# A change to a kernel

A Trainium2 kernel in raw Bass. Each change is traced through the code before it is run; then its result is given, and at the end why.

## The inputs

From the reference program:

~~~python
D_MODEL = 1024
BATCH = 1
SEQ = 256
DEPTH = 2
DEC_BATCH = 1
DEC_SEQ = 1024
PAST_LEN = 128
HEAD_DIM = 64
D_MIX = D_MODEL
D_DIL = 3 * D_MIX // 8
D_NA = D_MIX // 4
D_CONV = D_MIX - D_DIL - D_NA
N_DIL_HEADS = D_DIL // HEAD_DIM
N_NA_HEADS = D_NA // HEAD_DIM
D_IN = 3 * D_MIX
CONV_WIDTH = 3
DIL_BRANCHES = ((128, 1), (512, 4), (2048, 16))
DIL_BLOCK = 128
GRID_W = 64
NA_ROWS = 8
NA_COLS = 16
NA_COL_BLOCK = 16
NA_KEY_COLS = 32
ROPE_THETA = 10000.0
D_FF = -(-8 * D_MODEL // (3 * 256)) * 256
RMS_EPS = 1e-6
kernel_name = 'hybrid_bidir_conv_dilated_natten_encoder'
_drawn_inputs = setup_inputs
def setup_inputs(seed: int = 0) -> dict:
    key = jax.random.key(seed)
    ks = jax.random.split(key, 14)
    nrm = lambda k, shape, scale: jax.random.normal(k, shape, jnp.float32) * scale
    gain = lambda k: 1.0 + 0.05 * jax.random.normal(k, (DEPTH, D_MODEL), jnp.float32)
    return {
        'x_prompt': nrm(ks[0], (BATCH, SEQ, D_MODEL), 1.0),
        'x_sample': nrm(ks[1], (DEC_BATCH, DEC_SEQ, D_MODEL), 1.0),
        'g_pre_mix': gain(ks[2]),
        'w_in': nrm(ks[3], (DEPTH, D_MODEL, D_IN), D_MODEL ** -0.5),
        'conv_w': nrm(ks[4], (DEPTH, CONV_WIDTH, D_CONV), CONV_WIDTH ** -0.5),
        'rpb': nrm(ks[5], (DEPTH, N_NA_HEADS, 2 * NA_ROWS - 1, 2 * NA_COLS - 1), 0.2),
        'w_out': nrm(ks[6], (DEPTH, D_MIX, D_MODEL), D_MIX ** -0.5),
        'g_post_mix': gain(ks[7]),
        'g_pre_ffn': gain(ks[8]),
        'w_gate': nrm(ks[9], (DEPTH, D_MODEL, D_FF), D_MODEL ** -0.5),
        'w_up': nrm(ks[10], (DEPTH, D_MODEL, D_FF), D_MODEL ** -0.5),
        'w_down': nrm(ks[11], (DEPTH, D_FF, D_MODEL), D_FF ** -0.5),
        'g_post_ffn': gain(ks[12]),
    }
def setup_inputs(seed=0):
    import zlib
    import numpy as np
    out = dict(_drawn_inputs(seed))
    spreads = {}
    factors = {}
    for name, (base, spread) in spreads.items():
        noise = np.random.default_rng([zlib.crc32(name.encode()), seed]).standard_normal(out[name].shape)
        drawn = base * np.exp(spread * noise) if base else spread * noise
        out[name] = __import__('jax').numpy.asarray(drawn.astype(out[name].dtype))
    for name, factor in factors.items():
        out[name] = (out[name] * factor).astype(out[name].dtype)
    return out
~~~

## The kernel

This version passes the check below. Parts that the changes do not touch are left out, as marked.

~~~python
from contextlib import ExitStack
import numpy as np
import concourse.bass as bass
from concourse import mybir
F32 = mybir.dt.float32
F32R = mybir.dt.float32r
ALU = mybir.AluOpType
ACT = mybir.ActivationFunctionType
P = 128
DEPTH = 2
D = 1024
KT = D // P
S_SAMPLE, S_PROMPT = 1024, 256
T = S_SAMPLE + S_PROMPT
CHUNKS = ((0, 512), (512, 512), (1024, 256))
NCH = len(CHUNKS)
# ... lines 17 to 19 left out
D_IN = 3 * D
# ... lines 21 to 46 left out
SUM_BANK = 7
# ... lines 48 to 59 left out
class Numbered(dict):
    def __init__(self, keys):
        super().__init__()
        for key in keys:
            assert key not in self, key
            self[key] = len(self) + 1
        self.made = 0
    def step(self, key):
        self.made += 1
        assert self[key] == self.made, (key, self[key], self.made)
        return 1
# ... lines 71 to 80 left out
for L in range(DEPTH):
# ... lines 82 to 97 left out
SPLIT = Numbered(WEIGHTS)
# ... lines 99 to 109 left out
def gate_up(L, s, c=None):
# ... lines 111 to 116 left out
def last_stage(L):
    first = first_block(L + 1) if L + 1 < DEPTH else []
# ... lines 119 to 121 left out
def groups():
    order = first_block(0)
    for L in range(DEPTH):
# ... lines 125 to 136 left out
GROUP = Numbered(groups())
# ... lines 138 to 142 left out
YO_DONE = Numbered(OUT)
ACC_DONE = Numbered(DN)
FC = [(L, f, c) for L, kind, f, c in GU if kind == "u"]
GATES = [(L, f, c) for L, kind, f, c in GU if kind == "g"]
GATE, SIG, SGR = Numbered(GATES), Numbered(GATES), Numbered(GATES)
HID, HID_HI, HID_LO = Numbered(FC), Numbered(FC), Numbered(FC)
def drains():
    order = []
    for L in range(DEPTH):
# ... lines 152 to 156 left out
DRAIN = Numbered(drains())
ROPED = [g for g in DRAIN if g[1] in "kq" and g[2] in DIL]
SWAP, SINE, ROPE = Numbered(ROPED), Numbered(ROPED), Numbered(ROPED)
def splits():
    order = []
    for L in range(DEPTH):
# ... lines 163 to 167 left out
    return order
STACK_HI, STACK_LO = Numbered(splits()), Numbered(splits())
EVENTS = [(-1, "x", c) for c in range(NCH)]
for L in range(DEPTH):
    for ph in range(2):
        e = 2 * L + ph
        if e < 2 * DEPTH - 1:
            order = ("y0", "y1", "x0", "y2", "x1", "x2") if ph else ("y0", "x0", "y1", "y2", "x1", "x2")
# ... lines 176 to 182 stand in the diff
    return same[at - 1] if at else None
def between(first, second):
    order = []
    for item, n in first:
        order.append(item)
        for _ in range(n):
            order.append(second.pop(0))
    return order + second
# ... lines 191 to 194 left out
def squares():
    order = sum((eight(-1, "x", c) for c in range(NCH)), [])
    for L in range(DEPTH):
# ... lines 198 to 203 left out
        if L + 1 < DEPTH:
# ... lines 205 to 208 left out
SQUARE = Numbered(squares())
ON_VECTOR = [(2 * L + 1, "x", 0) for L in range(DEPTH - 1)]
ADD = Numbered([q for q in SQUARE if q[3] and q[:3] not in ON_VECTOR])
ADD_V = Numbered([q for q in SQUARE if q[3] and q[:3] in ON_VECTOR])
Z_STEPS = [q for q in SQUARE if q[1] == "x" and q[0] >= 0]
Z_LAST = [(2 * DEPTH - 1, "x", c, k) for c in range(NCH) for k in range(KT)]
Z_HALF = Numbered(Z_STEPS + Z_LAST)
Z = Numbered(Z_STEPS + Z_LAST)
XHI = Numbered([q for q in SQUARE if q[1] == "x"])
XLO = Numbered([q for q in SQUARE if q[1] == "x"])
TP_BASE = [0]
for nb in range(DEPTH * BLOCKS):
    TP_BASE.append(TP_BASE[-1] + quad_starts(units_of(nb % BLOCKS))[-1])
MIXED = Numbered([(L, c, n) for L in range(DEPTH) for c in range(NCH) for n in range(len(MIXED_PIECES))])
# ... lines 223 to 239 left out
def build(nc, xt, w_in, w_out, w_gate, w_up, w_down, gains, conv_w, rpb, tables, small, mixed,
          parked, out):
    with ExitStack() as ctx:
        at = [SCRATCH]
        def place(name, shape, dt=F32, offset=None):
            size = int(np.prod(shape[1:])) * 4
            if offset is None:
                offset, at[0] = at[0], at[0] + (size + 31) // 32 * 32
            assert offset + size <= TOP, (name, offset + size)
            return nc.alloc_sbuf_tensor_at(name, shape, dt, offset=offset)
        XH = [place(f"XH{c}", [P, KT, n], F32R) for c, (t0, n) in enumerate(CHUNKS)]
        x_at = at[0]
        XL = [place(f"XL{c}", [P, KT, n], F32R) for c, (t0, n) in enumerate(CHUNKS)]
        X = [place(f"X{c}", [P, KT, n], offset=x_at + KT * t0 * 4) for c, (t0, n) in enumerate(CHUNKS)]
        RS = place("RS", [P, T])
        w_at = at[0]
        at[0] += 5 * 8192
        EYE = place("EYE", [P, 2 * P + GRID_W])
# ... lines 258 to 264 stand in the diff
                [base + o for o in (91136, 57344, 65536, 73728, 32768)]
        WH = [place(f"WH{s}", [P, KT, P], F32R, offset=o) for s, o in enumerate(slots)]
        WL = [place(f"WL{s}", [P, KT, P], F32R, offset=o + 4096) for s, o in enumerate(slots)]
        RAW = [place(f"RAW{s}", [P, KT, P], offset=o + 4096) for s, o in enumerate(slots)]
        QS = [place(f"QS{h}", [P, T], F32R, offset=base + 5120 * h) for h in range(2)]
        KH = [place(f"KH{h}", [P, T], F32R, offset=base + 10240 + 5120 * h) for h in range(2)]
        KL = [place(f"KL{h}", [P, T], F32R, offset=base + 20480 + 5120 * h) for h in range(2)]
        V = place("V", [P, TILES, 2, P], F32R, offset=base + 30720)
        PR = place("PR", [P, 2, 1024], offset=base + 40960)
        pt = (w_at + 4 * 8192, base + 49152)
        PTH = [place(f"PTH{i}", [P, 2, 4, P], F32R, offset=o) for i, o in enumerate(pt)]
        PTL = [place(f"PTL{i}", [P, 2, 4, P], F32R, offset=o + 4096) for i, o in enumerate(pt)]
        TA = place("TA", [P, T + 4], offset=base + 57344)
        TB = place("TB", [P, T + 4], offset=base + 62496)
        TC = place("TC", [P, T + 4], offset=base + 67648)
        YB = place("YB", [P, T], offset=base + 72800)
        TAB = place("TAB", [P, 2 * T + 1920], offset=base + 77920)
        COS, SIN, LOG = TAB[:, 0:T], TAB[:, T:2 * T], TAB[:, 2 * T:]
        EB = place("EB", [P, 2, 14, GRID_W], offset=base + 77920)
        IB = place("IB", [P, 2, 10, GRID_W], offset=base + 85088)
        STAT = place("STAT", [P, 16], offset=base + 95840)
        NM, SM, RC, CW = STAT[:, 0:4], STAT[:, 4:8], STAT[:, 8:12], STAT[:, 12:15]
        OT = place("OT", [P, 2, HD], offset=base + 95904)
        YN = place("YN", [P, 2, P], offset=base + 96416)
        YO = [place(f"YO{c}", [P, KT, CHUNKS[c][1]], offset=base + o)
              for c, o in enumerate((0, 16384, 82944))]
        ACC = [place(f"ACC{c}", [P, KT, n], offset=base + KT * t0 * 4) for c, (t0, n) in enumerate(CHUNKS)]
        SQ = {k: place(f"SQ{k}", [P, 2, 512], offset=base + o) for k, o in (("y", 40960), ("x", 45056))}
        SS2 = place("SS2", [P, 256], offset=base + 81920)
        SS = {k: place(f"SS{k}", [P, 512], offset=base + o) for k, o in (("y", 49152), ("x", 51200))}
        RT = [place(f"RT{i}", [P, 512], offset=base + 53248 + 2048 * i) for i in range(2)]
        HH = [place(f"HH{t}", [P, T], F32R, offset=base + 57344 + 5120 * t) for t in range(2)]
        HL = [place(f"HL{t}", [P, T], F32R, offset=base + 67584 + 5120 * t) for t in range(2)]
        HF = [place(f"HF{t}", [P, T], offset=base + 67584 + 5120 * t) for t in range(2)]
        SG = place("SG", [P, T], offset=base + 77824)
        PS = ctx.enter_context(nc.psum_tensor("PS", [P, 8, 512], F32))
        def sem(name):
            return ctx.enter_context(nc.semaphore(name))
# ... lines 303 to 338 left out
        s_recip = sem("recip")
# ... lines 340 to 352 left out
        s_sig = sem("sig")
        s_sgr = sem("sgr")
        s_h = sem("h")
        s_hh = sem("hh")
        s_hl = sem("hl")
        s_acc = sem("acc")
        s_sq = sem("sq")
# ... lines 360 to 366 stand in the diff
        s_zh = sem("zh")
        s_z = sem("z")
        s_xh = sem("xh")
        s_xl = sem("xl")
        def final(unit):
            L, kind, i = unit
            return GROUP[(L, "d", i // 2, 2, KT - 1)] if kind == "d" else GROUP[unit + (2,)]
# ... lines 374 to 387 left out
        def span(c):
            return slice(CHUNKS[c][0], CHUNKS[c][0] + CHUNKS[c][1])
        block = ctx.enter_context(nc.Block())
        @block.sync
        def _(sp):
# ... lines 393 to 408 left out
            def chunk_of(flat, c):
                t0, n = CHUNKS[c]
# ... lines 411 to 421 left out
            def store(e, c):
                sp.wait_ge(s_z, Z[e, "x", c, KT - 1])
                dst = chunk_of(out if e == 2 * DEPTH - 1 else parked[e % 2], c)
# ... lines 425 to 430 left out
            def biases(L, j):
                sp.wait_ge(s_masked, NU * (BLOCKS * L + 3 + j))
                for half in range(2):
                    rows = slice(1, 15) if half == 0 else slice(0, 14)
                    for h in range(2):
                        sp.dma_start(EB[64 * half:64 * half + 64, h, :, :], rpb[L, 2 * j + h, :, rows, :]) \
# ... lines 437 to 451 left out
            for L in range(DEPTH):
# ... lines 453 to 470 left out
                for c, (t0, n) in enumerate(CHUNKS):
# ... lines 472 to 505 left out
                if L + 1 < DEPTH:
# ... lines 507 to 522 left out
            for c in range(NCH):
                sp.wait_ge(s_zst[c], 16 * 2 * DEPTH)
        @block.gpsimd
        def _(pool):
# ... lines 527 to 530 left out
                                        ALU.subtract).then_inc(s_lo, 1)
            def add(e, kind, c, k):
                if k == 0:
                    return
                n = CHUNKS[c][1]
                pool.wait_ge(s_sq, SQUARE[e, kind, c, k])
                if k > 1:
                    pool.wait_ge(s_add, ADD[e, kind, c, k - 1])
# ... lines 539 to 544 stand in the diff
                    .then_inc(s_sgr, SGR.step((L, f, c)))
            def gate_conv(L, j):
                for t0, n, o in CONV_PARTS:
                    pool.wait_ge(s_drained, DRAIN[L, "h", j, 2])
                    pool.wait_ge(s_edge, 3 * (3 * L + j + 1))
                    nc.gpsimd.tensor_tensor(TC[:, o:o + n], TA[:, t0:t0 + n], TB[:, t0:t0 + n],
                                            ALU.mult).then_inc(s_gated, 1)
            def convolved(L, j):
                for t0, n, o in CONV_PARTS:
                    pool.wait_ge(s_drained, DRAIN[L, "b", j, 2])
                    pool.wait_ge(s_tap, 3 * (3 * L + j + 1))
                    nc.gpsimd.tensor_tensor(TB[:, t0:t0 + n], TB[:, t0:t0 + n],
                                            TA[:, o - 1:o - 1 + n], ALU.mult).then_inc(s_convolved, 1)
            def mixed_low(L, c, m):
                b0, b1 = MIXED_PIECES[m]
                pool.wait_ge(s_mhi, MIXED[L, c, m])
                nc.gpsimd.tensor_tensor(XL[c][:, b0:b1, :], X[c][:, b0:b1, :],
                                        XH[c][:, b0:b1, :].bitcast(F32), ALU.subtract) \
# ... lines 563 to 571 stand in the diff
                for b in DIL:
                    if b:
                        low((L, "h", b))
                    low((L, "b", b))
                    low((L, "k", b + 1))
                    low((L, "q", b + 1))
                    gate_conv(L, b)
                    low((L, "v", b + 1))
# ... lines 580 to 585 left out
                for c, unit in ((0, 4), (1, 5), (2, None)):
                    for m in range(4):
                        mixed_low(L, c, m)
                    if unit:
                        low((L, "o", unit))
                low((L, "o", 6))
                low((L, "o", 7))
                e = 2 * L
# ... lines 594 to 599 stand in the diff
                            new += 1
                        if c == 1 and i == 7:
                            low((L, "g", 0))
# ... lines 603 to 618 stand in the diff
                        low((L, "u", f))
                    for c in range(NCH):
                        scaled_gate(L, 2 * s, c)
                    low((L, "d", 2 * s))
                    low((L, "d", 2 * s + 1))
                    for c in range(NCH):
                        scaled_gate(L, 2 * s + 1, c)
                f = 2 * END
                e = 2 * L + 1
                for i in (f, f + 1):
                    low((L, "g", i))
                    low((L, "u", i))
                scaled_gate(L, f, 0)
                scaled_gate(L, f + 1, 0)
                low((L, "d", f))
                low((L, "d", f + 1))
# ... lines 635 to 658 stand in the diff
                s = SLOT[unit]
                act.wait_ge(s_load[s], LOADED[unit])
                nc.scalar.activation(WH[s][:, :, :], RAW[s][:, :, :], ACT.Copy) \
                    .then_inc(s_hi, SPLIT.step(unit))
            def square(src, e, kind, c, k):
                n = CHUNKS[c][1]
                if k == 0:
                    before = earlier((e, kind, c))
                    if sums(e, kind, c) is SS2:
                        act.wait_ge(*added(KT - 1, e, kind, c - 1))
                    elif before:
                        act.wait_ge(s_sumd, SUMMED[before])
                    dst = sums(e, kind, c)[:, 0:n]
                else:
                    if k >= 3:
# ... lines 674 to 684 stand in the diff
                if kind == "y" and c == 2:
                    act.wait_ge(s_z, Z[e, "x", 0, KT - 1])
                dst = RT[c % 2][:, 0:n] if kind == "y" else RS[:, span(c)]
                nc.scalar.activation(dst, PS[:, SUM_BANK, 0:n], ACT.Copy) \
                    .then_inc(s_rstd, RSTD.step((e, kind, c)))
            def new_high(e, c, k):
                act.wait_ge(s_z, Z[e, "x", c, k])
                nc.scalar.activation(XH[c][:, k, :], stream(e)[c][:, k, :], ACT.Copy, scale=next_gain(e, k)) \
                    .then_inc(s_xh, XHI.step((e, "x", c, k)))
            def square_new(e, c, k):
                square(stream(e)[c][:, k, :], e, "x", c, k)
            def first_high(c, k):
                act.wait_ge(s_xin[k // 2 if c == 0 else 3 + c], 16)
                nc.scalar.activation(XH[c][:, k, :], ACC[c][:, k, :], ACT.Copy,
                                     scale=next_gain(-1, k)).then_inc(s_xh, XHI.step((-1, "x", c, k)))
            def swap(L, part, b, c):
# ... lines 701 to 703 left out
                ps = PS[:, bank_of(L, part, b, c), 0:CHUNKS[c][1]]
# ... lines 705 to 713 left out
            def split_k(L, b, c):
# ... lines 715 to 719 left out
                for h in range(2):
                    own = TB[64 * h:64 * h + 64, span(c)]
                    for half in (h, 1 - h):
                        ins = nc.scalar.activation(KH[h][64 * half:64 * half + 64, span(c)], own, ACT.Copy)
# ... lines 724 to 729 left out
            def split_v(nb, parts):
                for g in parts:
                    bank, a, n = VBANKS[g]
                    act.wait_ge(s_vt, 3 * nb + g + 1)
                    ps = PS[:, bank, 0:n * P].rearrange("p (t h d) -> p t h d", h=2, d=HD)
                    nc.scalar.activation(V[:, a:a + n, :, 0:HD], ps, ACT.Copy).then_inc(s_vh, 1)
            def attention(L, b, beside):
# ... lines 737 to 739 left out
                def exp(u):
                    i, h, k0, nkt = units[u]
                    act.wait_ge(s_masked, first + u + 1)
                    nc.scalar.activation(PR[:, u % 2, 0:nkt * P], PR[:, u % 2, 0:nkt * P], ACT.Exp,
                                         scale=-1.0, bias=NM[:, u % 4:u % 4 + 1],
                                         accum_out=SM[:, u % 4:u % 4 + 1]).then_inc(s_exped, 1)
                def o_low(u):
# ... lines 747 to 750 left out
                    nc.scalar.activation(OT[:, u % 2, :], PS[:, banks[u % 2], HD:P],
                                         ACT.Copy, scale=RC[:, u % 4:u % 4 + 1]).then_inc(s_o_tmp, 1)
                def y_block(i):
                    act.wait_ge(s_yt, TILES * nb + i + 1)
                    ps = PS[:, banks[1], 0:P]
                    if b == LAST:
                        c = min(i // 4, 2)
                        at = i * P - CHUNKS[c][0]
# ... lines 759 to 764 left out
                for u in range(NU + 2):
                    if u < NU:
                        for g, (a, n) in enumerate(quads(units[u][3])):
# ... lines 768 to 770 left out
                            nc.scalar.activation(
                                PTH[u % 2][:, g, 0:n, :].rearrange("p t q -> p (t q)"),
                                PS[:, 4 + g, 0:n * P], ACT.Copy).then_inc(s_pth, 1)
# ... lines 774 to 791 left out
            def out_drain(L, c, i):
                e, n = 2 * L, CHUNKS[c][1]
                ps = PS[:, OUT_BANK(c, i), 0:n]
# ... lines 795 to 801 left out
            def hidden_high(L, f, c):
                act.wait_ge(s_h, HID[L, f, c])
                nc.scalar.activation(HH[f % 2][:, span(c)], HF[f % 2][:, span(c)], ACT.Copy) \
                    .then_inc(s_hh, HID_HI.step((L, f, c)))
# ... lines 806 to 810 left out
            high((0, "k", 0))
            for k in range(KT):
                first_high(0, k)
                if k in (3, 5):
                    high((0, "q" if k == 3 else "v", 0))
            for c in (1, 2):
                for k in range(KT):
                    first_high(c, k)
# ... lines 819 to 827 stand in the diff
            high((0, "h", 0))
            for L in range(DEPTH):
                e = 2 * L - 1
# ... lines 831 to 837 stand in the diff
                split_k(L, 0, 0)
                split_q(L, 0, 0)
                swap(L, "k", 0, 2)
                swap(L, "q", 0, 2)
                for c in (1, 2):
                    split_k(L, 0, c)
                    split_q(L, 0, c)
# ... lines 845 to 884 left out
                    if b != LAST:
                        store_block(L, b)
                high((L, "o", 6))
                high((L, "o", 7))
                e = 2 * L
                for c in range(NCH):
                    new = squared = 0
# ... lines 892 to 898 stand in the diff
                            new += 1
                        for _ in range(SQUARE_PACE[i] if c == 1 else 0):
                            square_new(e, 0, squared)
                            squared += 1
# ... lines 903 to 916 stand in the diff
                    square_new(e, 1, k)
# ... lines 918 to 933 stand in the diff
                    silu(L, f, 2)
                    hidden_high(L, f, 2)
                for s in range(1, END):
                    for f in (2 * s, 2 * s + 1):
                        high((L, "g", f))
                        high((L, "u", f))
                    for f in (2 * s, 2 * s + 1):
# ... lines 941 to 945 left out
                        for c in range(NCH):
                            hidden_high(L, f, c)
                f = 2 * END
                e = 2 * L + 1
                more_layers = L + 1 < DEPTH
# ... lines 951 to 953 left out
                silu(L, f, 0)
                hidden_high(L, f, 0)
                silu(L, f + 1, 0)
                high((L, "d", f))
                high((L, "d", f + 1))
                hidden_high(L, f + 1, 0)
                silu(L, f, 1)
# ... lines 961 to 967 stand in the diff
                silu(L, f + 1, 1)
                for k in range(2, 3) if more_layers else ():
                    new_high(e, 0, k)
                hidden_high(L, f + 1, 1)
                silu(L, f, 2)
                for k in range(KT):
                    square_acc(L, 1, k)
                    if more_layers and k in (1, 3, 5):
                        new_high(e, 0, 3 + k // 2)
                if more_layers:
# ... lines 978 to 984 stand in the diff
                hidden_high(L, f + 1, 2)
                if more_layers:
                    for k in range(KT):
# ... lines 988 to 994 stand in the diff
                    for k in range(4):
                        square_acc(L, 2, k)
                    new_high(e, 1, 4)
                    for k in range(4, KT):
# ... lines 999 to 1025 stand in the diff
                if k > 1:
                    dve.wait_ge(s_addv, ADD_V[e, kind, c, k - 1])
                nc.vector.tensor_tensor(SS[kind][:, 0:n], SS[kind][:, 0:n], SQ[kind][:, k % 2, 0:n],
                                        ALU.add).then_inc(s_addv, ADD_V.step((e, kind, c, k)))
            def step(e, c, k):
                Y = stream(e)[c]
                if k == 0:
                    dve.wait_ge(s_rstd, RSTD[e, "y", c])
                    dve.wait_ge(s_res[c], 16 * (e + 1))
                    if e % 2 == 0:
                        dve.wait_ge(s_yo, YO_DONE[e // 2, "o", KT - 1, c])
                if k < KT:
                    key, z = (e, "x", c, k), Y[:, k, :]
                    nc.vector.scalar_tensor_tensor(z, z, post_gain(e, k), RT[c % 2][:, 0:CHUNKS[c][1]],
                                                   ALU.mult, ALU.mult).then_inc(s_zh, Z_HALF.step(key))
                    dve.wait_ge(s_zh, Z_HALF[key])
                    nc.vector.tensor_tensor(z, z, X[c][:, k, :], ALU.add).then_inc(s_z, Z.step(key))
                if k and e < 2 * DEPTH - 1:
                    key = (e, "x", c, k - 1)
                    dve.wait_ge(s_xh, XHI[key])
                    nc.vector.scalar_tensor_tensor(XL[c][:, k - 1, :], Y[:, k - 1, :], next_gain(e, k - 1),
                                                   XH[c][:, k - 1, :].bitcast(F32), ALU.mult,
                                                   ALU.subtract).then_inc(s_xl, XLO.step(key))
# ... lines 1049 to 1055 left out
            def norm_tables(L, c):
                if c == 0:
                    dve.wait_ge(s_tab, 16 * (L + 1))
                dve.wait_ge(s_rstd, RSTD[2 * L - 1, "x", c])
# ... lines 1060 to 1062 left out
            def drain(L, part, b, c):
# ... lines 1064 to 1079 left out
                ps = PS[:, bank_of(*key), 0:CHUNKS[c][1]]
# ... lines 1081 to 1086 left out
            def rope(L, part, b, c):
# ... lines 1088 to 1099 left out
                nc.vector.tensor_tensor(Z, Z, turned, ALU.add).then_inc(s_rope, ROPE.step(key))
            def low_k(L, b, c):
                dve.wait_ge(s_stack_hi, STACK_HI[L, "k", b, c])
                for h in range(2):
                    own = slice(64 * h, 64 * h + 64)
                    for half in (h, 1 - h):
                        ins = nc.vector.tensor_tensor(KL[h][64 * half:64 * half + 64, span(c)],
# ... lines 1107 to 1116 left out
            def split_v(nb):
                for g, (bank, a, n) in enumerate(VBANKS):
                    dve.wait_ge(s_vh, 3 * nb + g + 1)
                    ps = PS[:, bank, 0:n * P].rearrange("p (t h d) -> p t h d", h=2, d=HD)
                    nc.vector.tensor_tensor(V[:, a:a + n, :, HD:P], ps, V[:, a:a + n, :, 0:HD].bitcast(F32),
                                            ALU.subtract).then_inc(s_vl, 1)
            def attention(L, b, table, beside=None):
# ... lines 1124 to 1126 left out
                def mask(u):
# ... lines 1128 to 1132 left out
                    ps = PS[:, 2 * (u % 2):2 * (u % 2) + 2, :].rearrange("p b n -> p (b n)")
                    nc.vector.tensor_tensor_reduce(PR[:, u % 2, 0:nkt * P], ps[:, 0:nkt * P],
                                                   table(i, h, nkt), -1.0, 3e38, ALU.add, ALU.min,
                                                   NM[:, u % 4:u % 4 + 1]).then_inc(s_masked, 1)
                def normalise(u):
# ... lines 1138 to 1141 left out
                    nc.vector.scalar_tensor_tensor(YN[:, i % 2, h * HD:h * HD + HD],
                                                   PS[:, banks[u % 2], 0:HD],
                                                   RC[:, u % 4:u % 4 + 1], OT[:, u % 2, :],
                                                   ALU.mult, ALU.add).then_inc(s_y, 1)
                def y_low(i):
                    c = min(i // 4, 2)
                    at = i * P - CHUNKS[c][0]
                    dve.wait_ge(s_yb, TILES * nb + i + 1)
                    nc.vector.tensor_tensor(XL[c][:, LAST, at:at + P], PS[:, banks[1], 0:P],
# ... lines 1151 to 1155 left out
                for u in range(NU + 2):
                    if beside is not None:
                        beside(u)
                    if u < NU:
                        for g, (a, n) in enumerate(quads(units[u][3])):
                            dve.wait_ge(s_pth, tp + starts[u] + g + 1)
                            high = PTH[u % 2][:, g, 0:n, :].rearrange("p t q -> p (t q)")
                            nc.vector.tensor_tensor(
                                PTL[u % 2][:, g, 0:n, :].rearrange("p t q -> p (t q)"),
                                PS[:, 4 + g, 0:n * P], high.bitcast(F32), ALU.subtract) \
# ... lines 1166 to 1168 left out
                    if u < NU:
                        dve.wait_ge(s_exped, first + u + 1)
                        nc.vector.reciprocal(RC[:, u % 4:u % 4 + 1], SM[:, u % 4:u % 4 + 1]) \
# ... lines 1172 to 1185 left out
            def gate(L, f, c):
                dve.wait_ge(s_group, GROUP[L, "g", f, c])
                nc.vector.tensor_tensor(SG[:, span(c)], PS[:, bank_of(L, "g", f, c), 0:CHUNKS[c][1]],
                                        RS[:, span(c)], ALU.mult).then_inc(s_gate, GATE.step((L, f, c)))
            def hidden(L, f, c):
                dve.wait_ge(s_group, GROUP[L, "u", f, c])
                dve.wait_ge(s_sgr, SGR[L, f, c])
                nc.vector.tensor_tensor(HF[f % 2][:, span(c)], PS[:, bank_of(L, "u", f, c), 0:CHUNKS[c][1]],
# ... lines 1194 to 1198 left out
            def accumulate(L, s, c, k):
# ... lines 1200 to 1202 left out
                dve.wait_ge(s_group, GROUP[key])
                ps = PS[:, bank_of(*key), 0:CHUNKS[c][1]]
                if s == 0:
                    ins = nc.vector.tensor_copy(ACC[c][:, k, :], ps)
                else:
                    ins = nc.vector.tensor_tensor(ACC[c][:, k, :], ACC[c][:, k, :], ps, ALU.add)
                ins.then_inc(s_acc, ACC_DONE.step(key))
            nc.vector.memset(EPSC[:, :], EPS).then_inc(s_eps, 1)
# ... lines 1211 to 1217 stand in the diff
                    if c == 2:
                        low_k(L, 0, 0)
                        low_q(L, 0, 0)
                    norm_tables(L, c)
# ... lines 1222 to 1229 stand in the diff
                    low_k(L, 0, c)
                    low_q(L, 0, c)
                for b in range(BLOCKS):
                    if b and b in DIL:
                        drain(L, "k", b, 0)
                        rope(L, "k", b, 0)
                        drain(L, "k", b, 1)
                        rope(L, "k", b, 1)
# ... lines 1238 to 1254 left out
                    if b in DIL:
                        for c in range(NCH):
                            drain(L, "c", b, c)
                        def convolution(u):
# ... lines 1259 to 1269 left out
                            if u in (11, 13):
                                tap = {11: 0, 13: 2}[u]
                                dve.wait_ge(s_tap, 3 * (3 * L + b) + (1 if tap == 0 else 2))
                                nc.vector.scalar_tensor_tensor(TA[:, 0:T + 1], TC[:, tap:tap + T + 1],
                                                               CW[:, tap:tap + 1], TA[:, 0:T + 1],
                                                               ALU.mult, ALU.add).then_inc(s_tap, 1)
# ... lines 1276 to 1278 left out
                    else:
# ... lines 1280 to 1296 left out
                        nc.vector.tensor_tensor(e3, e3, cmask.unsqueeze(1).to_broadcast([P, 28, GRID_W]),
                                                ALU.add).then_inc(s_biased, 1)
                        dve.wait_ge(s_biased, done + 1)
                        nc.vector.tensor_copy(IB[:, :, :, :], EB[:, :, 2:12, :]).then_inc(s_biased, 1)
                        dve.wait_ge(s_biased, done + 2)
                        nc.vector.memset(IB[0:64, :, 8:10, :], MASKED).then_inc(s_biased, 1)
                        nc.vector.memset(IB[64:128, :, 0:1, :], MASKED).then_inc(s_biased, 1)
                        nc.vector.memset(IB[64:128, :, 9:10, :], MASKED).then_inc(s_biased, 1)
# ... lines 1305 to 1331 stand in the diff
                    gate(L, f, 2)
                    hidden(L, f, 2)
                for c in range(NCH):
                    for k in range(KT):
                        accumulate(L, 0, c, k)
                for s in range(1, END):
                    for f in (2 * s, 2 * s + 1):
# ... lines 1339 to 1346 left out
                e = 2 * L + 1
                more_layers = L + 1 < DEPTH
                gate(L, f, 0)
                hidden(L, f, 0)
                gate(L, f + 1, 0)
                hidden(L, f + 1, 0)
                gate(L, f, 1)
# ... lines 1354 to 1360 stand in the diff
                step(e, 0, 2)
                hidden(L, f + 1, 1)
                gate(L, f, 2)
                for k in range(KT):
                    accumulate(L, END, 1, k)
                    if k in (1, 3, 5):
# ... lines 1367 to 1373 stand in the diff
                if more_layers:
                    for k in range(1, KT):
# ... lines 1376 to 1383 stand in the diff
                    for k in range(4, KT):
                        accumulate(L, END, 2, k)
                    for k in range(5, KT + 1):
                        step(e, 1, k)
                else:
                    for k in range(4):
                        step(e, 1, k)
                    for k in range(KT):
# ... lines 1392 to 1401 stand in the diff
                    dve.wait_ge(s_rstd, RSTD[e, "x", 0])
        @block.tensor
        def _(pe):
            def products(out, wh, wl, xh, xl, first, last):
                nc.tensor.matmul(out, wh, xh, start=first, stop=False)
                nc.tensor.matmul(out, wh, xl, start=False, stop=False)
                return nc.tensor.matmul(out, wl, xh, start=False, stop=last)
            def tiles(key, ts, order=tuple(range(KT))):
                c, s = key[3], SLOT[key[:3]]
                out = PS[:, bank_of(*key), 0:CHUNKS[c][1]]
# ... lines 1412 to 1427 left out
            def sum_squares(e, kind, c):
                pe.wait_ge(*added(KT - 1, e, kind, c))
                if SUMMED[e, kind, c] > 1:
                    pe.wait_ge(s_rstd, SUMMED[e, kind, c] - 1)
                for j in range(CHUNKS[c][1] // P):
                    last = nc.tensor.matmul(PS[:, SUM_BANK, j:j + 1], sums(e, kind, c)[:, j * P:(j + 1) * P],
                                            ones[:, 0:1], start=True, stop=True)
                last.then_inc(s_sumd, SUMMED.step((e, kind, c)))
            def spread(e, kind, c):
                pe.wait_ge(s_inverted, INVERTED[e, kind, c])
                for j in range(CHUNKS[c][1] // P):
                    last = nc.tensor.transpose(PS[:, SUM_BANK, j * P:(j + 1) * P],
                                               RI[:, j:j + 1].to_broadcast([P, P]), ident)
                last.then_inc(s_spread, SPREAD.step((e, kind, c)))
# ... lines 1442 to 1478 left out
            def turn_v(nb):
                for g, (bank, a, n) in enumerate(VBANKS):
                    if g == 2:
                        pe.wait_ge(s_vl, 3 * nb + 1)
                    for j in range(n):
                        t = a + j
                        last = nc.tensor.transpose(PS[:, bank, j * P:(j + 1) * P],
                                                   YB[:, t * P:(t + 1) * P], ident)
                    last.then_inc(s_vt, 1)
            def attention(L, b, beside=None):
# ... lines 1489 to 1491 left out
                def scores(u):
# ... lines 1493 to 1496 left out
                    for a, n in quads(nkt):
                        keys = slice((k0 + a) * P, (k0 + a + n) * P)
                        bank = PS[:, 2 * (u % 2) + a // 4, 0:n * P]
# ... lines 1500 to 1502 left out
                def turn(u):
# ... lines 1504 to 1507 left out
                    for g, (a, n) in enumerate(quads(nkt)):
                        for j in range(n):
                            last = nc.tensor.transpose(
                                PS[:, 4 + g, j * P:(j + 1) * P],
                                PR[:, u % 2, (a + j) * P:(a + j + 1) * P], ident)
                        last.then_inc(s_tp, 1)
                def values(u):
# ... lines 1515 to 1523 left out
                    o = PS[:, banks[u % 2], 0:P]
# ... lines 1525 to 1532 left out
                def turn_y(i):
                    pe.wait_ge(s_y, first + 2 * i + 2)
                    nc.tensor.transpose(PS[:, banks[1], 0:P], YN[:, i % 2, :], ident).then_inc(s_yt, 1)
# ... lines 1536 to 1584 left out
            def down_groups(L, s, c, event=None):
                t0, n = CHUNKS[c]
                pe.wait_ge(s_lo, SPLIT[L, "d", 2 * s + 1])
                pe.wait_ge(s_hl, HID_LO[L, 2 * s + 1, c])
                for k in range(KT):
# ... lines 1590 to 1595 left out
                    for t in range(2):
                        w = SLOT[L, "d", 2 * s + t]
                        last = products(PS[:, bank_of(*key), 0:n], WH[w][:, k, :], WL[w][:, k, :],
# ... lines 1599 to 1603 left out
            for L in range(DEPTH):
# ... lines 1605 to 1623 left out
                for b in range(BLOCKS):
# ... lines 1625 to 1627 left out
                    if b in DIL:
                        conv_first(L, b)
                        def convolution(u, half):
# ... lines 1631 to 1634 left out
                            if u % 2 == 0 and half == 0:
# ... lines 1636 to 1638 left out
                            t = 4 * (u % 2) + 2 * half
# ... lines 1640 to 1673 left out
                if L + 1 < DEPTH:
# ... lines 1675 to 1686 left out
def bank_of(L, kind, i, c, k=0):
    if kind in "kqv" or kind == "c":
        n = 9 + c if kind == "c" else 3 * c + "kqv".index(kind) if i == 0 else 3 * "kqv".index(kind) + c
        return n % 7 if i == 0 else n % 6
    if kind in "hb":
# ... lines 1692 to 1697 left out
def kernel(x_prompt, x_sample, g_pre_mix, w_in, conv_w, rpb, w_out, g_post_mix,
# ... lines 1699 to 1704 left out
    xt = np.concatenate([xt[:, :, t0:t0 + n].reshape(P, KT * n) for t0, n in CHUNKS], 1)
    def units(w):
        w = np.asarray(w)
        n = w.shape[2] // P
        return w.reshape(DEPTH, KT, P, n, P).transpose(0, 3, 2, 1, 4).reshape(DEPTH, n, P, KT * P)
    gains = np.stack([np.asarray(g) for g in (g_pre_mix, g_post_mix, g_pre_ffn, g_post_ffn)], 1)
    gains = gains.reshape(DEPTH * 4 * KT, P).T
    taps = np.asarray(conv_w).reshape(DEPTH, 3, D_CONV // P, P).transpose(0, 2, 3, 1)
# ... lines 1713 to 1716 left out
    arrays = {"xt": xt, "w_in": units(w_in), "w_out": units(w_out), "w_gate": units(w_gate),
              "w_up": units(w_up), "w_down": np.asarray(w_down).reshape(DEPTH, FT, P, D),
# ... lines 1719 to 1722 left out
    parked = [nc.dram_tensor(f"parked{i}", [P, KT * T], F32, kind="Internal").ap() for i in range(2)]
# ... lines 1724 to 1727 left out
    y = np.concatenate([y[:, KT * t0:KT * (t0 + n)].reshape(P, KT, n) for t0, n in CHUNKS], 2)
    y = np.ascontiguousarray(y.transpose(2, 1, 0).reshape(T, D))
    return y[S_SAMPLE:][None], y[:S_SAMPLE][None]
~~~

## The check

Each version is built for the chip and then run in the instruction-level simulator with its race detector on. The run must end, and the outputs must be finite and agree with the reference within bounds. A version can fail by a data race, a semaphore race, a deadlock, NaN or inf, wrong values, a read of memory that it has not written, or a refusal by the build. The simulator fills memory that was never written with NaN and refuses most reads of bytes that still belong to an earlier tile. The race detector takes semaphore waits and drains, with what follows from them, as order. Queue order serves between TensorE's matmuls and transposes, except in the row-tile case below; on another engine it does not order a compute instruction's write after an earlier compute instruction's read, whatever the distance. It also counts as data races, when nothing orders them, two engines on one PSUM bank and 32-partition quadrant, reads included; two matmuls from different row tiles of one tiling mode into one bank and quadrant; and two Pool instructions in which different Q7 cores both read or both write the same 16 partitions, the cores being counted from each operand's start partition. A wait on an engine's compute instruction covers its earlier compute instructions. Most reads of SBUF or PSUM bytes last written under another tensor's name are refused, padding included.

## Change 1, to the kernel above

~~~diff
--- before.py
+++ after.py
@@ -176,7 +176,7 @@
             EVENTS += [(e, k[0], int(k[1])) for k in order]
         else:
             EVENTS += [(e, "y", c) for c in range(NCH)]
-SUMMED, ROOTED, INVERTED, SPREAD, RSTD = (Numbered(EVENTS) for _ in range(5))
+SUMMED, MEANT, INVERTED, SPREAD, RSTD = (Numbered(EVENTS) for _ in range(5))
 def earlier(event):
     same = [ev for ev in EVENTS if ev[1] == event[1]]
     at = same.index(event)
@@ -258,7 +258,8 @@
         ident, ones, cmask = EYE[:, 0:P], EYE[:, P:2 * P], EYE[:, 2 * P:]
         G = place("G", [P, DEPTH * 4 * KT])
         EPSC = place("EPSC", [P, 1])
-        RQ = place("RQ", [P, 4])
+        TINY = place("TINY", [P, 8])
+        RQ, HALF = TINY[:, 0:4], TINY[:, 4:8]
         RI = place("RI", [P, 4])
         base = at[0]
         slots = [w_at + 8192 * s for s in range(5)] + \
@@ -360,7 +361,8 @@
         s_add = sem("add")
         s_addv = sem("addv")
         s_sumd = sem("sumd")
-        s_rooted = sem("rooted")
+        s_meant = sem("meant")
+        s_half = sem("half")
         s_inverted = sem("inverted")
         s_spread = sem("spread")
         s_rstd = sem("rstd")
@@ -539,6 +541,11 @@
                 into = sums(e, kind, c)[:, 0:n]
                 nc.gpsimd.tensor_tensor(into, into, SQ[kind][:, k % 2, 0:n], ALU.add) \
                     .then_inc(s_add, ADD.step((e, kind, c, k)))
+            def invert(e, kind, c):
+                nj = CHUNKS[c][1] // P
+                pool.wait_ge(s_meant, MEANT[e, kind, c])
+                nc.gpsimd.tensor_tensor(RI[:, 0:nj], RQ[:, 0:nj], HALF[:, 0:nj], ALU.pow) \
+                    .then_inc(s_inverted, INVERTED.step((e, kind, c)))
             def scaled_gate(L, f, c):
                 pool.wait_ge(s_sig, SIG[L, f, c])
                 nc.gpsimd.tensor_tensor(SG[:, span(c)], SG[:, span(c)], RS[:, span(c)], ALU.mult) \
@@ -563,9 +570,12 @@
                     .then_inc(s_mlo, 1)
             for part in "kqv":
                 low((0, part, 0))
+            nc.gpsimd.memset(HALF[:, :], -0.5).then_inc(s_half, 1)
+            pool.wait_ge(s_half, 1)
             for c in range(NCH):
                 for k in range(KT):
                     add(-1, "x", c, k)
+                invert(-1, "x", c)
             low((0, "c", 0))
             low((0, "h", 0))
             for L in range(DEPTH):
@@ -594,6 +604,10 @@
                 for c in range(NCH):
                     new = 0
                     for i in range(KT):
+                        if (c, i) in ((1, 1), (2, 3)):
+                            invert(e, "y", c - 1)
+                        if (c, i) == (2, 1):
+                            invert(e, "x", 0)
                         add(e, "y", c, i)
                         for _ in range(SQUARE_PACE[i] if c == 1 else 0):
                             add(e, "x", 0, new)
@@ -603,16 +617,22 @@
                         if c == 2 and i in (4, 5, 6):
                             low((L,) + {4: ("u", 0), 5: ("g", 1), 6: ("u", 1)}[i])
                 scaled_gate(L, 0, 0)
+                invert(e, "y", 2)
                 for k in range(KT):
                     add(e, "x", 1, k)
                 scaled_gate(L, 1, 0)
-                for k in range(KT):
+                invert(e, "x", 1)
+                for k in range(5):
+                    add(e, "x", 2, k)
+                scaled_gate(L, 0, 1)
+                for k in range(5, KT):
                     add(e, "x", 2, k)
                 low((L, "d", 0))
                 low((L, "d", 1))
-                for c in (1, 2):
-                    for f in (0, 1):
-                        scaled_gate(L, f, c)
+                scaled_gate(L, 1, 1)
+                invert(e, "x", 2)
+                scaled_gate(L, 0, 2)
+                scaled_gate(L, 1, 2)
                 for s in range(1, END):
                     for f in (2 * s, 2 * s + 1):
                         low((L, "g", f))
@@ -635,24 +655,30 @@
                 scaled_gate(L, f, 1)
                 for k in range(KT):
                     add(e, "y", 0, k)
+                invert(e, "y", 0)
                 scaled_gate(L, f + 1, 1)
                 scaled_gate(L, f, 2)
                 for k in range(KT):
                     add(e, "y", 1, k)
                 if L + 1 < DEPTH:
                     low((L + 1, "k", 0))
+                invert(e, "y", 1)
+                if L + 1 < DEPTH:
                     scaled_gate(L, f + 1, 2)
                     low((L + 1, "q", 0))
                     low((L + 1, "v", 0))
+                    invert(e, "x", 0)
                     for kind, c in (("y", 2), ("x", 1), ("x", 2)):
                         for k in range(KT):
                             add(e, kind, c, k)
+                        invert(e, kind, c)
                     low((L + 1, "c", 0))
                     low((L + 1, "h", 0))
                 else:
                     scaled_gate(L, f + 1, 2)
                     for k in range(KT):
                         add(e, "y", 2, k)
+                    invert(e, "y", 2)
         @block.scalar
         def _(act):
             def high(unit):
@@ -674,11 +700,11 @@
                         act.wait_ge(*added(k - 2, e, kind, c))
                     dst = SQ[kind][:, k % 2, 0:n]
                 nc.scalar.activation(dst, src, ACT.Square).then_inc(s_sq, SQUARE.step((e, kind, c, k)))
-            def root(e, kind, c):
+            def mean(e, kind, c):
                 act.wait_ge(s_sumd, SUMMED[e, kind, c])
                 nj = CHUNKS[c][1] // P
-                nc.scalar.activation(RQ[:, 0:nj], PS[:, SUM_BANK, 0:nj], ACT.Sqrt, scale=1.0 / D,
-                                     bias=EPSC[:, 0:1]).then_inc(s_rooted, ROOTED.step((e, kind, c)))
+                nc.scalar.activation(RQ[:, 0:nj], PS[:, SUM_BANK, 0:nj], ACT.Identity, scale=1.0 / D,
+                                     bias=EPSC[:, 0:1]).then_inc(s_meant, MEANT.step((e, kind, c)))
             def keep(e, kind, c):
                 n = CHUNKS[c][1]
                 act.wait_ge(s_spread, SPREAD[e, kind, c])
@@ -819,9 +845,9 @@
                 for k in range(KT):
                     square(ACC[c - 1][:, k, :], -1, "x", c - 1, k)
                 if c == 1:
-                    root(-1, "x", 0)
-            keep(-1, "x", 0)
-            root(-1, "x", 1)
+                    mean(-1, "x", 0)
+                    keep(-1, "x", 0)
+            mean(-1, "x", 1)
             for k in range(KT):
                 square(ACC[2][:, k, :], -1, "x", 2, k)
             high((0, "c", 0))
@@ -831,7 +857,7 @@
                 swap(L, "k", 0, 0)
                 swap(L, "q", 0, 0)
                 keep(e, "x", 1)
-                root(e, "x", 2)
+                mean(e, "x", 2)
                 swap(L, "k", 0, 1)
                 swap(L, "q", 0, 1)
                 keep(e, "x", 2)
@@ -892,7 +918,7 @@
                     for i in range(KT):
                         out_drain(L, c, i)
                         if (c, i) in ((1, 0), (2, 2)):
-                            root(e, "y", c - 1)
+                            mean(e, "y", c - 1)
                             keep(e, "y", c - 1)
                         for _ in range(HIGH_PACE[c][i] if c else 0):
                             new_high(e, c - 1, new)
@@ -903,14 +929,14 @@
                         if c == 1 and i == 7:
                             high((L, "g", 0))
                         if (c, i) == (2, 0):
-                            root(e, "x", 0)
+                            mean(e, "x", 0)
                             keep(e, "x", 0)
                         if c == 2 and i in (4, 5, 6):
                             high((L,) + {4: ("u", 0), 5: ("g", 1), 6: ("u", 1)}[i])
                 for k in range(new, KT):
                     new_high(e, 1, k)
                 silu(L, 0, 0)
-                root(e, "y", 2)
+                mean(e, "y", 2)
                 keep(e, "y", 2)
                 for k in range(KT):
                     new_high(e, 2, k)
@@ -918,16 +944,20 @@
                 hidden_high(L, 0, 0)
                 silu(L, 1, 0)
                 hidden_high(L, 1, 0)
-                for k in range(KT):
+                mean(e, "x", 1)
+                keep(e, "x", 1)
+                for k in range(3):
                     square_new(e, 2, k)
-                root(e, "x", 1)
-                keep(e, "x", 1)
                 silu(L, 0, 1)
+                for k in range(3, 6):
+                    square_new(e, 2, k)
+                hidden_high(L, 0, 1)
+                for k in range(6, KT):
+                    square_new(e, 2, k)
                 high((L, "d", 0))
                 high((L, "d", 1))
-                hidden_high(L, 0, 1)
                 silu(L, 1, 1)
-                root(e, "x", 2)
+                mean(e, "x", 2)
                 keep(e, "x", 2)
                 hidden_high(L, 1, 1)
                 for f in (0, 1):
@@ -961,7 +991,7 @@
                 for k in range(KT):
                     square_acc(L, 0, k)
                 hidden_high(L, f, 1)
-                root(e, "y", 0)
+                mean(e, "y", 0)
                 keep(e, "y", 0)
                 for k in range(2) if more_layers else ():
                     new_high(e, 0, k)
@@ -978,7 +1008,7 @@
                     high((L + 1, "k", 0))
                 hidden_high(L, f, 2)
                 silu(L, f + 1, 2)
-                root(e, "y", 1)
+                mean(e, "y", 1)
                 for k in (6, 7) if more_layers else ():
                     new_high(e, 0, k)
                 keep(e, "y", 1)
@@ -988,7 +1018,7 @@
                         square_new(e, 0, k)
                     high((L + 1, "q", 0))
                     high((L + 1, "v", 0))
-                    root(e, "x", 0)
+                    mean(e, "x", 0)
                     for k in range(4):
                         new_high(e, 1, k)
                     keep(e, "x", 0)
@@ -999,27 +1029,23 @@
                         square_acc(L, 2, k)
                     for k in range(5, KT):
                         new_high(e, 1, k)
-                    root(e, "y", 2)
+                    mean(e, "y", 2)
                     keep(e, "y", 2)
                     for k in range(KT):
                         new_high(e, 2, k)
                         square_new(e, 1, k)
+                    mean(e, "x", 1)
                     for k in range(KT):
                         square_new(e, 2, k)
-                    root(e, "x", 1)
                     high((L + 1, "c", 0))
                     high((L + 1, "h", 0))
                 else:
                     for k in range(KT):
                         square_acc(L, 2, k)
-                    root(e, "y", 2)
+                    mean(e, "y", 2)
                     keep(e, "y", 2)
         @block.vector
         def _(dve):
-            def recip(e, kind, c):
-                nj = CHUNKS[c][1] // P
-                dve.wait_ge(s_rooted, ROOTED[e, kind, c])
-                nc.vector.reciprocal(RI[:, 0:nj], RQ[:, 0:nj]).then_inc(s_inverted, INVERTED.step((e, kind, c)))
             def add_square(e, kind, c, k):
                 n = CHUNKS[c][1]
                 dve.wait_ge(s_sq, SQUARE[e, kind, c, k])
@@ -1211,7 +1237,6 @@
             dve.wait_ge(s_gains, 16)
             for c in range(NCH):
                 first_low(c)
-            recip(-1, "x", 0)
             for L in range(DEPTH):
                 e = 2 * L - 1
                 for c in range(NCH):
@@ -1222,8 +1247,6 @@
                     drain(L, "k", 0, c)
                     drain(L, "q", 0, c)
                     drain(L, "v", 0, c)
-                    if c < 2:
-                        recip(e, "x", c + 1)
                     rope(L, "k", 0, c)
                     rope(L, "q", 0, c)
                 for c in (1, 2):
@@ -1305,27 +1328,21 @@
                         dve.wait_ge(s_biased, done + 5)
                         attention(L, b, na_table)
                 e = 2 * L
-                recip(e, "y", 0)
                 for k in range(KT + 1):
                     step(e, 0, k)
-                recip(e, "x", 0)
-                recip(e, "y", 1)
                 for k in range(KT + 1):
                     step(e, 1, k)
                 dve.wait_ge(s_rstd, RSTD[e, "x", 0])
                 gate(L, 0, 0)
-                recip(e, "y", 2)
                 for k in range(KT + 1):
                     step(e, 2, k)
                 hidden(L, 0, 0)
                 gate(L, 1, 0)
                 hidden(L, 1, 0)
-                recip(e, "x", 1)
                 dve.wait_ge(s_rstd, RSTD[e, "x", 1])
                 gate(L, 0, 1)
                 hidden(L, 0, 1)
                 gate(L, 1, 1)
-                recip(e, "x", 2)
                 hidden(L, 1, 1)
                 dve.wait_ge(s_rstd, RSTD[e, "x", 2])
                 for f in (0, 1):
@@ -1354,7 +1371,6 @@
                 for k in range(KT):
                     accumulate(L, END, 0, k)
                 hidden(L, f, 1)
-                recip(e, "y", 0)
                 for k in range(2):
                     step(e, 0, k)
                 gate(L, f + 1, 1)
@@ -1367,7 +1383,6 @@
                         step(e, 0, 3 + k // 2)
                 hidden(L, f, 2)
                 gate(L, f + 1, 2)
-                recip(e, "y", 1)
                 for k in range(6, KT + 1):
                     step(e, 0, k)
                 hidden(L, f + 1, 2)
@@ -1376,8 +1391,6 @@
                         add_square(e, "x", 0, k)
                     for k in range(4):
                         step(e, 1, k)
-                        if k == 0:
-                            recip(e, "x", 0)
                     for k in range(4):
                         accumulate(L, END, 2, k)
                     step(e, 1, 4)
@@ -1392,10 +1405,6 @@
                         accumulate(L, END, 2, k)
                     for k in range(4, KT + 1):
                         step(e, 1, k)
-                        if k == 6:
-                            recip(e, "y", 2)
-                if more_layers:
-                    recip(e, "y", 2)
                 for k in range(KT + 1):
                     step(e, 2, k)
                 if more_layers:
~~~

### Trace

1. The diff in order.
- `ROOTED` becomes `MEANT`.
- `RQ` becomes columns 0:4 of `TINY`, and `HALF` is columns 4:8.
- Semaphore `rooted` becomes `meant`; `half` is new.
- Pool gains `invert`, a `pow` of `RQ` by `HALF` into `RI`, and a memset of `HALF`.
- Pool calls `invert` in the start, out-projection, first FFN stage and last FFN stage; `scaled_gate` and x2 adds are re-interleaved.
- ACT: `root` (Sqrt) becomes `mean` (Identity). `keep(-1,"x",0)` moves into the c==1 trip. Mean/keep x1 moves ahead of the x2 squares.
- DVE: `recip` and all its calls go, with their waits on `s_rooted`.

2. Space and first writes. `RQ` [P,4] was 16 bytes, rounded to 32; `TINY` [P,8] is exactly 32, so later offsets stay. Who writes `HALF`? The Pool memset covers all 8 columns of its view's parent slice 4:8, increments `s_half`, and `pool.wait_ge(s_half, 1)` precedes the first `invert`. `RQ` is written under `TINY` by ACT before `s_meant` rises. The bytes of the two views are disjoint.

3. Operands. `RQ`, `HALF`, `RI` are SBUF fp32, so Pool touches no PSUM; the PSUM read stays on ACT. The Trainium skill does not say whether Pool's `tensor_tensor` takes `pow`; no printed line refuses it. Value: (ss/1024+eps)^-0.5, equal to the former reciprocal of a root, with a positive base. Identity takes scale and the bias pointer as the affine. The first wait for `EPSC` is in left-out lines, but `mean(-1,"x",0)` stands where `root` stood.

4. Can `RQ` or `RI` be overwritten while in use? The next `mean` waits `s_sumd`; `sum_squares` waits `s_rstd` for the previous event; that increment is on `keep`, which waits `s_spread`, and `spread` waits `s_inverted`. So event n's Pool read of `RQ` and PE read of `RI` end before event n+1 begins. The spread's overwrite of bank 7 also follows `mean`'s read, through `s_meant` and `s_inverted`. Closed.

5. Numbering. Start events are x0, x1, x2 = 1, 2, 3, and Pool's loop matches. Phase 0 order is y0,x0,y1,y2,x1,x2. Pool inverts y0 at (1,1), x0 at (2,1), y1 at (2,3), then y2, x1, x2. Phase 1 is y0,y1,x0,y2,x1,x2; Pool does y0, y1, x0, then y2, x1, x2. The last layer's is y0,y1,y2. ACT's means and keeps run in the same orders, so no `step` assert trips.

6. Start, for deadlock. Pool: adds x0, invert 1, adds x1, invert 2, adds x2, invert 3. ACT: squares x0, mean, keep; squares x1, mean; squares x2. The x1 squares with k>=3 wait on adds that follow invert 1, and invert 1 needs only a mean already ahead of them. The x1 sum needs `s_rstd` >= 1, given by the moved keep. Could keep x0 wait on chunk 2's highs? Bank 0 is needed again by q of chunk 2, and its drain needs RSTD x0; the exact PE order is left out.

7. `invert(-1,"x",2)` now precedes `low((0,"c",0))`, and ACT's mean x2 follows two swaps and keep x1. If PE needed the c unit before summing x2 this would be a cycle. Banks for c are 2,3,4; bank 3 holds k of chunk 1, whose ACT swap follows mean x2, so the second c group cannot come before it. Only c chunk 0 could; the PE lines are left out and nothing printed shows that.

8. Out-projection. At (1,1) Pool inverts y0; ACT does out_drain(1,0), mean, keep. Trip (1,0) of Pool holds `SQUARE_PACE[0]` x adds: 0 or 1 waits for nothing, since k=0 returns. The constant is left out. At (2,1), ACT has done out_drain(2,0), mean x0. At (2,3), Pool's add y2,2 needs square 2 from out_drain(2,2), which ACT issues before mean y1. All clear.

9. First FFN stage. Pool: gate(0,0), invert y2, adds x1, gate(1,0), invert x1, adds x2 0..4, gate(0,1), adds 5..7, lows, gate(1,1), invert x2, two gates. ACT: silu(0,0), mean y2, ..., silu(1,0), hidden_high(1,0), mean/keep x1, squares 0..2, silu(0,1), squares 3..5, hidden_high(0,1), squares 6,7, highs, silu(1,1), mean/keep x2. Square 5 needs add 3, before gate(0,1). Gate(0,1) needs square 4, ahead of hidden_high(0,1). Square 7 needs add 5, after gate(0,1), already served. Invert x2 follows gate(1,1), whose silu precedes mean x2. SGR order (0,0),(1,0),(0,1),(1,1),(0,2),(1,2) is unchanged. No cycle.

10. Last FFN stage. Pool inverts y1 after low k; ACT's mean y1 follows high k and silu(f+1,2), then new_high 6,7 need DVE steps that wait on neither. DVE's hidden(f+1,2) needs gate(f+1,2) after invert y1. The former `recip(e,"y",1)` preceded that hidden on DVE, so the sum never depended on it. For x0, adds are on DVE, the mean follows them through `s_sumd`, and y2's squares follow keep x0. Mean x1 before the x2 squares matches Pool's invert x1 before the x2 adds.

11. Orders lost with `recip`. `keep` no longer follows DVE's earlier reads through `s_inverted`. RS: DVE's gate reads are followed by the silu ACT waits for. RT: y2 has the explicit `s_z` wait for step(e,0,7); y0 and y1 of the next event follow new_high waits on Z for chunks 2 and 1. RT also lies over `PTL1` at base+53248; PE reads those bytes, having waited for DVE, before the spread keep waits on. In-place `step` still waits RSTD after all squares.

12. Forecast. The riskiest new access is Pool's `RI` write against PE's transpose reads, closed by `s_rstd` in `sum_squares`. What remains is possible only: a cycle through the left-out PE order or `SQUARE_PACE[0]`, or a refusal of `pow`. The version should pass.

Verdict before the run: it passes the check (chance of passing: 80 in 100).

### Result

The version passed the check. It also gave the right result on a Trainium2 chip.

## Why change 1 passed

A near version deadlocked:

~~~text
DeadlockException: Deadlock detected!
simulate(): machine quiescent with 52 timeline(s) still parked — deadlock:
  core 0 I-1338: parked on SemWait { wait: SyncWait { sync_type: semaphore, id: 180, ant_name: Some("meant"), wait_mode: sem_ge_imm, wait_value: Some(14), wait_reg: None }, receive_overhead_ns: 35 }
  core 0 I-23274: parked on SemWait { wait: SyncWait { sync_type: semaphore, id: 182, ant_name: Some("inverted"), wait_mode: sem_ge_imm, wait_value: Some(14), wait_reg: None }, receive_overhead_ns: 29 }
~~~

From that version to this one:

~~~diff
--- before.py
+++ after.py
@@ -1035,7 +1035,7 @@
                         new_high(e, 2, k)
                         square_new(e, 1, k)
+                    mean(e, "x", 1)
                     for k in range(KT):
                         square_new(e, 2, k)
-                    mean(e, "x", 1)
                     high((L + 1, "c", 0))
                     high((L + 1, "h", 0))
~~~

The easiest place to break is the end of the first layer's FFN, where Pool now inverts between adds. After the x1 adds it calls `invert(e, kind, c)`, which waits `s_meant`; only then come the x2 adds. ACT's `square` has, for `k >= 3`, `act.wait_ge(*added(k - 2, e, kind, c))`, so x2 square 3 needs x2 add 1. That add is behind `invert(e, "x", 1)`. The line that keeps this right is `mean(e, "x", 1)`, printed before the loop of `square_new(e, 2, k)`.

The near version had that `mean` after the loop. Counted through `EVENTS`, three start events, six of phase 0, then y0, y1, x0, y2, x1 give x1 number 14. The message shows one wait on `meant` for 14, likely Pool's `invert`, and one on `inverted` for 14, likely PE's `spread`. ACT would likely be parked at square 3, ahead of the `mean` that Pool needs: a cycle.

Before change 1 the late `root(e, "x", 1)` was harmless, because `recip` ran on Vector and Pool's x2 adds waited only for squares and for Pool's own earlier adds. The deciding rule is that each engine's queue holds later work behind a blocked wait. The message shows two of the 52 parked waits, and both fit the cycle; ACT's own wait is not among them, and is read from the code.

`RQ` and `RI` reuse is closed by `pe.wait_ge(s_rstd, SUMMED[e, kind, c] - 1)`.

The trace in hindsight. Step 10 decided it: it noted that mean x1 before the x2 squares matches Pool's invert x1 before the x2 adds, though it did not work out square 3 against add 1 there. Step 2 is false in "covers all 8 columns of its view's parent slice 4:8": `HALF` is `TINY[:, 4:8]`, and the memset writes 4 columns. Steps 6, 7 and 8 rested partly on left-out lines: the PE order and `SQUARE_PACE[0]`. The pass settles those for this version, and settles that `pow` on Pool is accepted and accurate enough, since the run on the chip was right too.

To carry over. When work that waits on another engine is moved into a queue which also frees that engine's double buffer, check that the producer issues what the new wait needs before its first instruction that needs a buffer freed behind that wait.
